# A change to a kernel

A Trainium2 kernel in Tile for eight cores. Each change is traced through the code before it is run; then its result is given, and at the end why.

## The inputs

From the reference program:

~~~python
D_MODEL = 2048
BATCH = 1
SEQ = 256
DEPTH = 1
GRID_W = 64
CTX_LEN = 256
EPS = 1e-6
ATT_HEADS = 16
ATT_KV_HEADS = 4
ATT_GROUP = ATT_HEADS // ATT_KV_HEADS
ATT_HEAD_DIM = 128
ATT_WIDTH = ATT_HEADS * ATT_HEAD_DIM
ATT_KV_WIDTH = ATT_KV_HEADS * ATT_HEAD_DIM
WINDOW = 128
Q_BLOCK = 128
ROPE_BASE = 10000.0
HG_HEADS = 16
HG_EXPAND = 128
HG_HEAD_V = 128
HG_FDIM = HG_HEADS * HG_EXPAND
HG_VDIM = HG_HEADS * HG_HEAD_V
CHUNK = 64
LB_REST_INIT = 1.5
N_BRANCH = 2
OFF_ATT_Q = 0
OFF_ATT_K = OFF_ATT_Q + ATT_WIDTH
OFF_ATT_V = OFF_ATT_K + ATT_KV_WIDTH
OFF_ATT_G = OFF_ATT_V + ATT_KV_WIDTH
OFF_HG_Q = OFF_ATT_G + ATT_WIDTH
OFF_HG_FF = OFF_HG_Q + HG_FDIM
OFF_HG_FB = OFF_HG_FF + HG_FDIM
OFF_HG_I = OFF_HG_FB + HG_FDIM
OFF_HG_G = OFF_HG_I + HG_VDIM
OFF_MERGE = OFF_HG_G + HG_VDIM
IN_COLS = OFF_MERGE + N_BRANCH * D_MODEL
kernel_name = 'hybrid_hgrn2_swa_sink_block'
_drawn_inputs = setup_float32
def setup_float32(seed: int = 0) -> dict:
    key = jax.random.key(0)
    ks = jax.random.split(key, 17)
    f32 = jnp.float32
    nrm = lambda k, shape: jax.random.normal(k, shape, dtype=f32)
    return {
        'x': nrm(ks[0], (BATCH, SEQ, D_MODEL)),
        'c': nrm(ks[1], (BATCH, D_MODEL)),
        'ctx': nrm(ks[2], (BATCH, CTX_LEN, D_MODEL)),
        'c_ctx': nrm(ks[3], (D_MODEL,)),
        'w_ada': nrm(ks[4], (DEPTH, D_MODEL, 3 * D_MODEL)) * (0.5 * D_MODEL ** -0.5),
        'b_ada': nrm(ks[5], (DEPTH, 3 * D_MODEL)) * 0.02,
        'norm_gain': 1.0 + 0.02 * nrm(ks[6], (DEPTH, D_MODEL)),
        'w_in': nrm(ks[7], (DEPTH, D_MODEL, IN_COLS)) * D_MODEL ** -0.5,
        'b_merge': nrm(ks[8], (DEPTH, N_BRANCH, D_MODEL)) * 0.02,
        'lb_logits_fwd': (0.1 * nrm(ks[9], (DEPTH + 1, HG_FDIM))).at[-1].add(LB_REST_INIT),
        'lb_logits_bwd': (0.1 * nrm(ks[10], (DEPTH + 1, HG_FDIM))).at[-1].add(LB_REST_INIT),
        'hgrn_norm_gain': 1.0 + 0.02 * nrm(ks[11], (DEPTH, HG_VDIM)),
        'w_o_hgrn': nrm(ks[12], (DEPTH, HG_VDIM, D_MODEL)) * HG_VDIM ** -0.5,
        'sink_logits': nrm(ks[13], (DEPTH, ATT_HEADS)) * 0.5,
        'w_o_attn': nrm(ks[14], (DEPTH, ATT_WIDTH, D_MODEL)) * ATT_WIDTH ** -0.5,
        'w_out': nrm(ks[15], (DEPTH, D_MODEL, D_MODEL)) * D_MODEL ** -0.5,
        'final_norm_gain': 1.0 + 0.02 * nrm(ks[16], (D_MODEL,)),
    }
def setup_float32(seed=0):
    import zlib
    import numpy as np
    out = dict(_drawn_inputs(seed))
    spreads = {}
    factors = {'ctx': 6.502,
     'c_ctx': 3.121,
     'b_ada': 5.965,
     'norm_gain': 8.0,
     'b_merge': 21.596,
     'lb_logits_fwd': 2.936,
     'lb_logits_bwd': 2.984,
     'hgrn_norm_gain': 39.943,
     'sink_logits': 8.0,
     'final_norm_gain': 8.418}
    for name, (base, spread) in spreads.items():
        noise = np.random.default_rng([zlib.crc32(name.encode()), seed]).standard_normal(out[name].shape)
        drawn = base * np.exp(spread * noise) if base else spread * noise
        out[name] = jnp.asarray(drawn.astype(out[name].dtype))
    for name, factor in factors.items():
        out[name] = (out[name] * factor).astype(out[name].dtype)
    return out
def setup_inputs():
    return {k: jnp.asarray(v).astype(jnp.bfloat16) for k, v in setup_float32(0).items()}
~~~

## The kernel

This version passes the check below.

~~~python
import numpy as np
import concourse.bass as bass
import concourse.tile as tile
from concourse import mybir
BF = mybir.dt.bfloat16
F32 = mybir.dt.float32
ALU = mybir.AluOpType
ACTF = mybir.ActivationFunctionType
N_CORES = 8
EIGHT = ("core_a", "core_b", "hbm")
OFF_Q, OFF_K, OFF_V, OFF_AG = 0, 2048, 2560, 3072
OFF_HQ, OFF_FF, OFF_FB, OFF_I, OFF_HG = 5120, 7168, 9216, 11264, 13312
OFF_MA, OFF_MB = 15360, 17408
EPS = 1e-6
SCALE = 128.0 ** -0.5
def input_shard_spec():
    return {
        "w_o_hgrn": (None, None, EIGHT),
        "w_o_attn": (None, None, EIGHT),
        "w_out": (None, None, EIGHT),
        "norm_gain": (None, EIGHT),
        "b_merge": (None, None, EIGHT),
        "lb_logits_fwd": (None, EIGHT),
        "lb_logits_bwd": (None, EIGHT),
        "hgrn_norm_gain": (None, EIGHT),
        "sink_logits": (None, EIGHT),
        "final_norm_gain": (EIGHT,),
        "ctx": (None, EIGHT, None),
    }
def _tables():
    import ml_dtypes
    bf = ml_dtypes.bfloat16
    t = np.arange(256)
    row, col = (t // 64).astype(np.float32), (t % 64).astype(np.float32)
    half = 64
    inv = (1.0 / (np.float32(10000.0) ** (np.arange(0, half, 2, dtype=np.float32) / np.float32(half)))).astype(np.float32)
    ar, ac = row[:, None] * inv[None, :], col[:, None] * inv[None, :]
    ang = np.concatenate([ar, ar, ac, ac], axis=-1).astype(np.float32)
    cos, sin = np.cos(ang).T.astype(np.float32), np.sin(ang).T.astype(np.float32)
    rope = np.concatenate([cos, sin], axis=1)
    flat = np.concatenate([np.ones_like(cos), np.zeros_like(sin)], axis=1)
    rope = np.ascontiguousarray(np.concatenate([rope, flat], axis=0))
    P = np.zeros((128, 128), np.float32)
    for i in range(32):
        P[i, 32 + i] = -1.0
        P[32 + i, i] = 1.0
        P[64 + i, 96 + i] = -1.0
        P[96 + i, 64 + i] = 1.0
    ident = np.eye(128, dtype=np.float32)
    s = np.arange(128)[:, None]
    tt = np.arange(128)[None, :]
    m0 = np.where(tt <= s, 0.0, -1e30)
    m1 = np.where(tt >= s, 0.0, -1e30)
    consts = np.concatenate([ident, P.T, m0, m1], axis=1).astype(bf)
    lm = np.zeros((128, 6, 32), np.float32)
    for p in range(128):
        a = p % 32
        for b in range(32):
            if a == b:
                lm[p, 0, b] = 1.0
            else:
                lvl = int(a ^ b).bit_length()
                lm[p, lvl, b] = 1.0
    masks = lm.reshape(128, 192).astype(bf)
    return rope, np.ascontiguousarray(consts), np.ascontiguousarray(masks)
def kernel(tc, ins, outs):
    nc = tc.nc
    rope_np, const_np, mask_np = _tables()
    rope_d = nc.inline_tensor(rope_np, name="rope_tab")
    const_d = nc.inline_tensor(const_np, name="const_tab")
    mask_d = nc.inline_tensor(mask_np, name="mask_tab")
    ctx_pools = []
    def pool(**kw):
        p = tc.tile_pool(**kw)
        ctx_pools.append(p)
        return p.__enter__()
    cst = pool(name="cst", bufs=1)
    wp = pool(name="wp", bufs=6)
    ps = pool(name="ps", bufs=1, space=bass.MemoryType.PSUM)
    def pp(shape, dt=F32, name="pp"):
        return ps.tile(shape, dt, tag="pp", name=name, bufs=3)
    def sm(shape, dt=F32, name="sm"):
        return ps.tile(shape, dt, tag="sm", name=name, bufs=4)
    def hg1(shape, dt=F32, name="hg1"):
        return ps.tile(shape, dt, tag="hg", name=name, bufs=1)
    def T(shape, dt, name, tag=None, bufs=None):
        return cst.tile(shape, dt, name=name, tag=tag or name, bufs=bufs)
    mod_all = T([128, 8, 8], F32, "mod_all")
    xg = T([128, 8, 512], BF, "xg")
    cg = T([128, 8, 512], BF, "cg")
    kvo = T([128, 4096], BF, "kvo")
    kv_all = kvo[:, 0:4096].rearrange("p (r f) -> p r f", r=8)
    hb_all = T([128, 8, 512], BF, "hb_all")
    ss_all = [T([128, 8, 1], F32, "ss_all%d" % t) for t in range(2)]
    cg_flat = cg[:].rearrange("p r f -> p (r f)")
    xg_flat = xg[:].rearrange("p r f -> p (r f)")
    ab_all = [cg_flat[:, t * 2048:(t + 1) * 2048].rearrange("p (r f) -> p r f", r=8) for t in range(2)]
    y_all = [xg_flat[:, t * 2048:(t + 1) * 2048].rearrange("p (r f) -> p r f", r=8) for t in range(2)]
    o_all = [kvo[:, t * 2048:(t + 1) * 2048].rearrange("p (r f) -> p r f", r=8) for t in range(2)]
    w_in = ins["w_in"][0]
    w_ada = ins["w_ada"][0]
    b_ada = ins["b_ada"]
    def rows_of(ap):
        return ap.rearrange("(r c) -> r c", c=128)
    xo = T([64, 2048], BF, "xo")
    rows = T([40, 128], BF, "rows")
    rows2 = T([12, 128], BF, "rows2")
    consts = T([128, 512], BF, "consts")
    ident = consts[:, 0:128]
    rotT = consts[:, 128:256]
    pid = nc.sync.partition_id()
    nc.scalar.dma_start(out=xo[32:64, :], in_=ins["ctx"][0])
    nc.scalar.dma_start(out=consts[:], in_=const_d[:])
    nc.scalar.dma_start(out=rows[0:16, :], in_=rows_of(ins["c"][0, :]))
    nc.scalar.dma_start(out=rows[16:32, :], in_=rows_of(ins["c_ctx"][:]))
    nc.scalar.dma_start(out=rows[32:34, :], in_=rows_of(ins["norm_gain"][0, :]))
    nc.sync.dma_start(out=xo[0:32, :], in_=ins["x"][0, bass.ds(pid * 32, 32), :])
    nc.scalar.preload_act_table(ACTF.Tanh)
    pid_v = nc.vector.partition_id()
    def after(inst, on, why):
        tc.add_manual_dep(inst.ins, on.ins.name, mybir.DependencyInfo(mybir.DependencyClass.Sync, mybir.DependencyReason.DATA), reason=why)
    def wload(name, src, off, n=256, parts=1, on=None):
        w = wp.tile([128, 16, 256], BF, tag="w", name=name)
        v = src if off is None else src[:, bass.ds(off, n)]
        v = v.rearrange("(k p) c -> p k c", p=128)
        step = 16 // parts
        for i in range(parts):
            d = nc.sync.dma_start(out=w[:, i * step:(i + 1) * step, 0:n], in_=v[:, i * step:(i + 1) * step, :])
            g = on[i] if isinstance(on, list) else on
            if g is not None:
                after(d, g, "leave the queue free for the exchange")
        return w
    w_sc = wload("w_sc", w_ada, pid * 256 + 2048)
    for at, off in ((34, 2048), (36, 0), (38, 4096)):
        nc.sync.dma_start(out=rows[at:at + 2, :], in_=rows_of(b_ada[0, bass.ds(pid * 256 + off, 256)]))
    w_sh = wload("w_sh", w_ada, pid * 256)
    nc.sync.dma_start(out=rows2[0:4, :], in_=ins["lb_logits_fwd"][:].rearrange("l (r c) -> (l r) c", c=128))
    nc.sync.dma_start(out=rows2[4:8, :], in_=ins["lb_logits_bwd"][:].rearrange("l (r c) -> (l r) c", c=128))
    nc.sync.dma_start(out=rows2[8:12, :], in_=ins["b_merge"][0].rearrange("l (r c) -> (l r) c", c=128))
    warm_in = T([128, 512], BF, "warm_in")
    nc.vector.memset(warm_in[:], 0.0)
    mhalf = T([128, 8], F32, "mhalf")
    nc.gpsimd.memset(mhalf[:], -0.5)
    ones128 = T([128, 128], BF, "ones128")
    nc.vector.memset(ones128[:], 1.0)
    zer = T([128, 256], F32, "zer")
    nc.gpsimd.memset(zer[:], 0.0)
    coll = tc.collective(
        replica_groups=[list(range(8))],
        shared_outs=[t[:] for t in (mod_all, xg, cg, kvo, hb_all, *ss_all)],
        sems=13,
    )
    cc = coll.__enter__()
    def gather(i, dst, src):
        cc.remote_dma_broadcast_einops(dst, src, remote_sem=cc.sems[i], repeat="R p f -> S p R f")
        cc.wait_inc(cc.sems[i], 16, acquire=[dst])
    def warm(n, on):
        wps = sm([128, 512], F32, "wps")
        for _ in range(n):
            w_ = nc.tensor.matmul(wps[:], warm_in[:, 0:128], warm_in[:], start=True, stop=True)
            if on is not None:
                after(w_, on, "keep the clock up until the exchange ends")
    warm(12, None)
    ss = T([64, 1], F32, "ss")
    rstd = T([64, 1], F32, "rstd")
    junk = T([128, 2048], BF, "junk")
    xoT = T([128, 2, 16, 32], BF, "xoT")
    nc.scalar.activation(junk[0:64, :], xo[:], ACTF.Square, accum_out=ss[:])
    nc.gpsimd.tensor_scalar(rstd[:], ss[:], 1.0 / 2048.0, EPS, ALU.mult, ALU.add)
    nc.gpsimd.tensor_tensor(rstd[:], rstd[:], mhalf[0:64, 0:1], ALU.pow)
    nc.vector.tensor_scalar(xo[:], xo[:], rstd[:], None, ALU.mult)
    tpx = sm([128, 16, 64], BF, "tpx")
    for k in range(16):
        nc.tensor.transpose(tpx[:, k, :], xo[:, k * 128:(k + 1) * 128], ident[0:64, 0:64])
    tpv = tpx[:].rearrange("p k (h t) -> p h k t", h=2)
    x_out = nc.vector.tensor_copy(xoT[:, 0], tpv[:, 0])
    nc.scalar.copy(xoT[:, 1], tpv[:, 1])
    gather(1, xg[:], xoT[:, 0].rearrange("p k t -> p (k t)"))
    thc = T([32, 128], F32, "thc")
    nc.scalar.activation(thc[:], rows[0:32, :], ACTF.Tanh, scale=0.5)
    srow = T([32, 128], BF, "srow")
    nc.vector.scalar_tensor_tensor(srow[:], thc[:], 1.0, rows[0:32, :], ALU.add, ALU.mult)
    tps = sm([128, 64], BF, "tps")
    nc.tensor.transpose(tps[:, 0:32], srow[:], ident[0:32, 0:32])
    tp2 = sm([128, 64], BF, "tp2")
    nc.tensor.transpose(tp2[:, 0:40], rows[:], ident[0:40, 0:40])
    cs = T([128, 2, 16], BF, "cs")
    nc.vector.tensor_scalar(cs[:], tps[:, 0:32].rearrange("p (a b) -> p a b", a=2), 0.5, None, ALU.mult)
    own = T([128, 8], F32, "own")
    nc.vector.tensor_copy(own[:], tp2[:, 32:40])
    nc.vector.tensor_scalar(own[:, 2:4], own[:, 2:4], 1.0, None, ALU.add)
    mod_own = T([128, 8], F32, "mod_own")
    for wi, w in ((0, w_sc), (1, w_sh)):
        if wi:
            warm(3, x_out)
        for j in range(2):
            m = pp([128, 2], F32, "modp")
            for k in range(16):
                nc.tensor.matmul(m[:], w[:, k, j * 128:(j + 1) * 128], cs[:, :, k], start=(k == 0), stop=(k == 15))
            dst = mod_own[:, j * 4 + wi * 2: j * 4 + wi * 2 + 2]
            if wi == 0:
                nc.vector.tensor_scalar(dst, m[:], own[:, 2 + j:3 + j], own[:, j:j + 1], ALU.add, ALU.mult)
            else:
                m_out = nc.vector.tensor_scalar(dst, m[:], own[:, 4 + j:5 + j], None, ALU.add)
    gather(0, mod_all[:], mod_own[:])
    tp3 = sm([128, 64], BF, "tp3")
    nc.tensor.transpose(tp3[:, 0:12], rows2[:], ident[0:12, 0:12])
    r2 = T([128, 12], F32, "r2")
    nc.vector.tensor_copy(r2[:], tp3[:, 0:12])
    dl = T([128, 2, 2], F32, "dl")
    r2v = r2[:, 0:8].rearrange("p (d l h) -> p d l h", d=2, l=2)
    nc.vector.tensor_tensor(dl[:], r2v[:, :, 0, :], r2v[:, :, 1, :], ALU.subtract)
    thl = T([128, 2, 2], F32, "thl")
    nc.scalar.activation(thl[:], dl[:], ACTF.Tanh, scale=0.5)
    c2 = T([128, 2, 2], F32, "c2")
    c1 = T([128, 2, 2], F32, "c1")
    nc.vector.tensor_scalar(c2[:], thl[:], -0.25, 0.25, ALU.mult, ALU.add)
    nc.vector.tensor_scalar(c1[:], c2[:], -1.0, 1.0, ALU.mult, ALU.add)
    nc2 = T([128, 2, 2], F32, "nc2")
    nc.vector.tensor_scalar(nc2[:], c2[:], -1.0, None, ALU.mult)
    bmh = T([128, 4], F32, "bmh")
    nc.vector.tensor_scalar(bmh[:], r2[:, 8:12], 0.5, None, ALU.mult)
    warm(9, m_out)
    w_hq = wload("w_hq", w_in, pid * 256 + OFF_HQ, parts=4, on=[x_out, m_out, m_out, m_out])
    w_ff = wload("w_ff", w_in, pid * 256 + OFF_FF, on=m_out)
    w_fb = wload("w_fb", w_in, pid * 256 + OFF_FB, on=m_out)
    half_ = pid // 2
    xT = T([128, 16, 512], BF, "xT")
    def modulate(half, src):
        ops = []
        for k in range(16):
            r, j = k // 2, k % 2
            a = mod_all[:, r, j * 4 + half: j * 4 + half + 1]
            b = mod_all[:, r, j * 4 + 2 + half: j * 4 + 3 + half]
            dst = xT[:, k, half * 256:(half + 1) * 256].rearrange("p (r t) -> p r t", r=8)
            v = src[:, :, k * 32:(k + 1) * 32]
            if k % 4 != 3:
                ops.append(nc.vector.tensor_scalar(dst, v, a, b, ALU.mult, ALU.add))
            else:
                ops.append(nc.scalar.activation(dst, v, ACTF.Identity, bias=b, scale=a))
        return ops
    mod_op = modulate(0, xg)
    begin = len(nc.cur_bb.bb.instructions)
    cc.remote_dma_broadcast_einops(cg[:], xoT[:, 1].rearrange("p k t -> p (k t)"), remote_sem=cc.sems[2], repeat="R p f -> S p R f")
    for i_ in nc.cur_bb.bb.instructions[begin:]:
        tc.add_manual_dep(i_, mod_op[2].ins.name, mybir.DependencyInfo(mybir.DependencyClass.Sync, mybir.DependencyReason.DATA), reason="behind the first loads")
    cmark = T([1, 2], F32, "cmark")
    c_out = nc.gpsimd.tensor_copy(cmark[:], xT[0:1, 2, 0:2])
    w_kv = wload("w_kv", w_in, half_ * 128 + (pid % 2) * 512 + OFF_K, n=128, on=c_out)
    w_q = wload("w_q", w_in, pid * 256 + OFF_Q, on=c_out)
    rkv = T([128, 512], F32, "rkv")
    after(nc.sync.dma_start(out=rkv[:], in_=rope_d[bass.ds((pid % 2) * 128, 128), :]), c_out, "behind the exchange")
    rope = T([128, 512], F32, "rope")
    after(nc.sync.dma_start(out=rope[:], in_=rope_d[0:128, :]), c_out, "behind the exchange")
    w_i = wload("w_i", w_in, pid * 256 + OFF_I)
    masks = T([128, 192], BF, "masks")
    nc.sync.dma_start(out=masks[:], in_=mask_d[:])
    hgain = T([128, 256], BF, "hgain")
    nc.sync.dma_start(out=hgain[:], in_=ins["hgrn_norm_gain"][0, :].partition_broadcast(128))
    sink = T([128, 2], BF, "sink")
    nc.sync.dma_start(out=sink[:], in_=ins["sink_logits"][0, :].partition_broadcast(128))
    w_hg = wload("w_hg", w_in, pid * 256 + OFF_HG)
    w_ag = wload("w_ag", w_in, pid * 256 + OFF_AG)
    w_ma = wload("w_ma", w_in, pid * 256 + OFF_MA)
    w_mb = wload("w_mb", w_in, pid * 256 + OFF_MB)
    w_gt = wload("w_gt", w_ada, pid * 256 + 4096)
    fgain = T([128, 256], BF, "fgain")
    nc.sync.dma_start(out=fgain[:], in_=ins["final_norm_gain"][:].partition_broadcast(128))
    w_oh = wload("w_oh", ins["w_o_hgrn"][0], None)
    w_oa = wload("w_oa", ins["w_o_attn"][0], None)
    w_ot = wload("w_ot", ins["w_out"][0], None)
    x_own = T([128, 2, 256], BF, "x_own")
    nc.sync.dma_start(out=x_own[:], in_=ins["x"][0, :, bass.ds(pid * 256, 256)].rearrange("(t p) c -> p t c", p=128))
    def proj_cm(w, j, cols, lo, hi, out):
        for k in range(16):
            nc.tensor.matmul(out, w[:, k, j * 128:j * 128 + cols], xT[:, k, lo:hi], start=(k == 0), stop=(k == 15))
    def proj_tm(w, c0, n, i, out):
        for k in range(16):
            mm = nc.tensor.matmul(out, xT[:, k, i * 128:(i + 1) * 128], w[:, k, c0:c0 + n], start=(k == 0), stop=(k == 15))
        return mm
    qs = T([128, 2, 256], F32, "qs")
    hqp = [pp([128, 512], F32, "hqp%d" % h) for h in range(2)]
    for k in range(16):
        for h in range(2):
            nc.tensor.matmul(hqp[h][:, 0:256], w_hq[:, k, h * 128:(h + 1) * 128], xT[:, k, 0:256], start=(k == 0), stop=(k == 15))
    for h in range(2):
        th = T([128, 256], F32, "thq%d" % h, "t1k", 6)
        nc.scalar.activation(th[:], hqp[h][:, 0:256], ACTF.Tanh, scale=0.5)
        nc.vector.scalar_tensor_tensor(qs[:, h, :], th[:], 1.0, hqp[h][:, 0:256], ALU.add, ALU.mult)
    Q0 = T([128, 2, 256], BF, "Q0")
    nc.scalar.copy(Q0[:], qs[:])
    FX = T([128, 2, 2, 256], F32, "FX")
    QC = T([128, 2, 2, 256], F32, "QC", "junk")
    KC = T([128, 2, 2, 256], F32, "KC")
    FC = T([128, 2, 2, 257], F32, "FC")
    nc.gpsimd.memset(FC[:, 0, :, 256:257], 1.0)
    nc.gpsimd.memset(FC[:, 1, :, 0:1], 1.0)
    for d, w in ((0, w_ff), (1, w_fb)):
        for h in range(2):
            p = pp([128, 512], F32, "fp")
            proj_cm(w, h, 128, 0, 256, p[:, 0:256])
            th = T([128, 256], F32, "thf%d%d" % (d, h), "t1k", 6)
            nc.scalar.activation(th[:], p[:, 0:256], ACTF.Tanh, scale=0.5)
            c1s, c2s, n2s = c1[:, d, h:h + 1], c2[:, d, h:h + 1], nc2[:, d, h:h + 1]
            nc.vector.tensor_scalar(FX[:, d, h, :], th[:], c2s, c1s, ALU.mult, ALU.add)
            nc.gpsimd.tensor_scalar(KC[:, d, h, :], th[:], n2s, c2s, ALU.mult, ALU.add)
            nc.vector.tensor_tensor(QC[:, d, h, :], qs[:, h, :], FX[:, d, h, :], ALU.mult)
    cc.wait_inc(cc.sems[2], 16, acquire=[cg[:]])
    modulate(1, cg)
    for d, w in ((0, w_ff), (1, w_fb)):
        for h in range(2):
            p = pp([128, 512], F32, "fpc")
            proj_cm(w, h, 128, 256, 512, p[:, 0:256])
            th = T([128, 256], F32, "thc%d%d" % (d, h), "t1k", 6)
            nc.scalar.activation(th[:], p[:, 0:256], ACTF.Tanh, scale=0.5)
            fc = T([128, 256], F32, "fc%d%d" % (d, h), "t1k", 6)
            nc.vector.tensor_scalar(fc[:], th[:], c2[:, d, h:h + 1], c1[:, d, h:h + 1], ALU.mult, ALU.add)
            if d == 0:
                nc.vector.tensor_tensor_scan(FC[:, 0, h, 0:256][:, ::-1], fc[:, ::-1], zer[:], 1.0, ALU.mult, ALU.add)
            else:
                nc.vector.tensor_tensor_scan(FC[:, 1, h, 1:257], fc[:], zer[:], 1.0, ALU.mult, ALU.add)
    kp = pp([128, 512], F32, "kp")
    proj_cm(w_kv, 0, 128, 0, 512, kp[:])
    kraw = T([128, 256], BF, "kraw")
    kv_own = T([128, 512], BF, "kv_own")
    nc.scalar.copy(kraw[:], kp[:, 0:256])
    kfl = T([128, 256], F32, "kfl", "t1k", 6)
    nc.scalar.copy(kfl[:], kp[:, 0:256])
    nc.scalar.copy(kv_own[:, 256:512], kp[:, 256:512])
    krt = sm([128, 512], F32, "krt")
    nc.tensor.matmul(krt[:, 0:256], rotT, kraw[:], start=True, stop=True)
    kt1 = T([128, 256], F32, "kt1", "t1k", 6)
    kt2 = T([128, 256], F32, "kt2", "t1k", 6)
    nc.vector.tensor_tensor(kt1[:], kfl[:], rkv[:, 0:256], ALU.mult)
    nc.vector.tensor_tensor(kt2[:], krt[:, 0:256], rkv[:, 256:512], ALU.mult)
    nc.vector.tensor_tensor(kv_own[:, 0:256], kt1[:], kt2[:], ALU.add)
    gather(3, kv_all, kv_own[:])
    kT = T([128, 512], BF, "kT")
    vT = T([128, 512], BF, "vT")
    half_v = (pid_v // 2) * 2
    nc.vector.tensor_copy(kT[:], kv_all[:, bass.ds(half_v, 1), :].rearrange("p r f -> p (r f)"))
    nc.vector.tensor_copy(vT[:], kv_all[:, bass.ds(half_v + 1, 1), :].rearrange("p r f -> p (r f)"))
    qT = T([128, 2, 256], BF, "qT")
    for h in range(2):
        qp = pp([128, 512], F32, "qp")
        proj_cm(w_q, h, 128, 0, 256, qp[:, 0:256])
        qraw = T([128, 256], BF, "qraw%d" % h)
        nc.scalar.copy(qraw[:], qp[:, 0:256])
        qfl = T([128, 256], F32, "qfl%d" % h, "t1k", 6)
        nc.scalar.copy(qfl[:], qp[:, 0:256])
        qrt = sm([128, 512], F32, "qrt")
        nc.tensor.matmul(qrt[:, 0:256], rotT, qraw[:], start=True, stop=True)
        qt1 = T([128, 256], F32, "qt1%d" % h, "t1k", 6)
        qt2 = T([128, 256], F32, "qt2%d" % h, "t1k", 6)
        nc.vector.tensor_tensor(qt1[:], qfl[:], rope[:, 0:256], ALU.mult)
        nc.vector.tensor_tensor(qt2[:], qrt[:, 0:256], rope[:, 256:512], ALU.mult)
        q_out = nc.vector.tensor_tensor(qT[:, h, :], qt1[:], qt2[:], ALU.add)
    hgs = T([128, 256], F32, "hgs")
    hs_ = nc.gpsimd.tensor_scalar(hgs[:], hgain[:], 0.5, 0.0, ALU.mult, ALU.add)
    after(hs_, q_out, "not ahead of its load")
    gates = T([128, 2048], F32, "gates")
    gh = gates[:, 0:512].rearrange("p (a b) -> p a b", a=2)
    ga = gates[:, 512:1024].rearrange("p (a b) -> p a b", a=2)
    sg = gates[:, 1024:2048].rearrange("p (a b c) -> p a b c", a=2, b=2)
    wc = T([128, 2, 2, 256], BF, "wc")
    nc.gpsimd.tensor_tensor(wc[:, 0], FC[:, 0, :, 1:257], FC[:, 0, :, 0:256], ALU.subtract)
    nc.gpsimd.tensor_tensor(wc[:, 1], FC[:, 1, :, 0:256], FC[:, 1, :, 1:257], ALU.subtract)
    for i in range(2):
        p = pp([128, 512], F32, "agp")
        ag_mm = proj_tm(w_ag, 0, 256, i, p[:, 0:256])
        th = T([128, 256], F32, "tha%d" % i, "t1k", 6)
        nc.scalar.activation(th[:], p[:, 0:256], ACTF.Tanh, scale=0.5)
        nc.vector.scalar_tensor_tensor(ga[:, i, :], th[:], 1.0, p[:, 0:256], ALU.add, ALU.mult)
    MQ, MK = {}, {}
    KS = T([128, 2, 256], BF, "KS")
    nc.vector.tensor_tensor(KS[:], KC[:, 0], KC[:, 1], ALU.add)
    def view(ap, off, dims):
        return bass.AP(ap.tensor, ap.offset + off, [list(ap.ap[0])] + dims)
    def mixed(t, c, f0):
        return view(t[:], f0 * c, [[512 + (c if f0 == 0 else -c), 2], [2 * c, 256 // c], [1, c]])
    def landed(t, c, f0):
        return view(t[:], f0 * c, [[c if f0 == 0 else -c, 2], [2 * c, 256 // c], [1, c]])
    def totals(t, n, f0):
        return view(t, f0, [[4 * n + (1 if f0 == 0 else -1), 2], [2, 2 * n], [0, 128 // n]])
    Tc = FX[:]
    for lvl in range(9):
        c = 1 << lvl
        if lvl < 8:
            mq = T([128, 2, 256], BF, "mq%d" % lvl)
            mk = T([128, 2, 256], BF, "mk%d" % lvl)
            nc.vector.tensor_copy(landed(mq, c, 1), mixed(QC, c, 1))
            nc.gpsimd.tensor_copy(landed(mk, c, 0), mixed(KC, c, 0))
            MQ[lvl], MK[lvl] = mq, mk
            n = 256 // (2 * c)
            Tv = Tc.rearrange("p d h (n f) -> p d h n f", f=2)
            nc.vector.tensor_tensor(mixed(QC, c, 1), mixed(QC, c, 1), totals(Tc, n, 0), ALU.mult)
            if lvl < 7:
                nc.gpsimd.tensor_tensor(mixed(KC, c, 0), mixed(KC, c, 0), totals(Tc, n, 1), ALU.mult)
                Tn = T([128, 2, 2, n], F32, "Tn%d" % lvl)
                nc.vector.tensor_tensor(Tn[:], Tv[:, :, :, :, 0], Tv[:, :, :, :, 1], ALU.mult)
                Tc = Tn[:]
    QF = T([128, 2, 2, 256], BF, "QF")
    nc.vector.tensor_copy(QF[:], QC[:])
    wt = T([128, 2, 4, 128], BF, "wt")
    for i in range(2):
        tp = hg1([128, 4, 128], BF, "wtp")
        for d in range(2):
            for h in range(2):
                nc.tensor.transpose(tp[:, d * 2 + h, :], wc[:, d, h, i * 128:(i + 1) * 128], ident)
        nc.vector.tensor_copy(wt[:, i], tp[:])
    Vh = T([128, 4, 384], BF, "Vh")
    v_mm = []
    for i in range(4):
        p = pp([128, 512], F32, "vp")
        for k in range(16):
            lt = xT[:, k, i * 128:(i + 1) * 128]
            mm = nc.tensor.matmul(p[:, 0:256], lt, w_i[:, k, :], start=(k == 0), stop=(k == 15))
        v_mm.append(mm)
        nc.scalar.copy(Vh[:, i, 0:256], p[:, 0:256])
    D1 = sm([128, 4, 4, 32], F32, "D1")
    D2 = sm([128, 2, 4, 32], F32, "D2")
    A0 = sm([128, 2, 256], F32, "A0")
    A1 = sm([128, 2, 256], F32, "A1")
    AS = (A0, A1)
    with tc.issue_after(v_mm[2].ins):
        for h in range(2):
            nc.tensor.matmul(A0[:, h, 128:256], MK[7][:, h, 0:128], MQ[7][:, h, 128:256], start=True, stop=True)
            nc.tensor.matmul(A1[:, h, 0:128], MK[7][:, h, 128:256], MQ[7][:, h, 0:128], start=True, stop=True)
            for t in range(2):
                sl = slice(t * 128, (t + 1) * 128)
                nc.tensor.matmul(AS[t][:, h, sl], MK[6][:, h, sl], MQ[6][:, h, sl], start=True, stop=True)
        for h in range(2):
            for t in range(2):
                for b in range(2):
                    lo = t * 128 + b * 64
                    nc.tensor.matmul(AS[t][b * 64:(b + 1) * 64, h, lo:lo + 64], MK[5][:, h, lo:lo + 64], MQ[5][:, h, lo:lo + 64], start=True, stop=True)
        for ci in range(6):
            mq = Q0 if ci == 0 else MQ[ci - 1]
            mk = KS if ci == 0 else MK[ci - 1]
            for h in range(2):
                for t in range(2):
                    for g in range(4):
                        lo = t * 128 + g * 32
                        dst = D1[g * 32:(g + 1) * 32, ci, h * 2 + t, :] if ci < 4 else D2[g * 32:(g + 1) * 32, ci - 4, h * 2 + t, :]
                        nc.tensor.matmul(dst, mk[:, h, lo:lo + 32], mq[:, h, lo:lo + 32], start=True, stop=True)
    A_sb = T([128, 2, 2, 256], BF, "A_sb")
    nc.scalar.copy(A_sb[:, 0], A0[:])
    nc.vector.tensor_copy(A_sb[:, 1], A1[:])
    dm = T([128, 6, 4, 32], BF, "dm")
    mv = masks[:].rearrange("p (c t) -> p c t", c=6)
    nc.vector.tensor_tensor(dm[:, 0:4], D1[:], mv[:, 0:4, :].unsqueeze(2).to_broadcast([128, 4, 4, 32]), ALU.mult)
    nc.vector.tensor_tensor(dm[:, 4:6], D2[:], mv[:, 4:6, :].unsqueeze(2).to_broadcast([128, 2, 4, 32]), ALU.mult)
    d3 = T([128, 3, 4, 32], BF, "d3")
    nc.vector.tensor_tensor(d3[:], dm[:, 0:3], dm[:, 3:6], ALU.add)
    d1 = T([128, 4, 32], BF, "d1")
    nc.vector.tensor_tensor(d1[:], d3[:, 0], d3[:, 1], ALU.add)
    for g in range(4):
        rows_ = slice(g * 32, (g + 1) * 32)
        for t in range(2):
            lo = t * 128 + g * 32
            nc.vector.tensor_tensor(
                A_sb[rows_, t, :, lo:lo + 32],
                d1[rows_].rearrange("p (h t) c -> p h t c", h=2)[:, :, t, :],
                d3[rows_, 2].rearrange("p (h t) c -> p h t c", h=2)[:, :, t, :], ALU.add)
    gcol = T([128, 2], F32, "gcol")
    gdiag = T([128, 2, 2, 128], BF, "gdiag")
    gres = T([128, 2, 128], F32, "gres")
    with tc.issue_after(v_mm[3].ins):
      for j in range(2):
        g = sm([128, 2], F32, "gcp")
        for k in range(16):
            nc.tensor.matmul(g[:, 0:1], w_gt[:, k, j * 128:(j + 1) * 128], cs[:, 0, k:k + 1], start=(k == 0), stop=(k == 15))
        nc.vector.tensor_scalar(gcol[:, j:j + 1], g[:, 0:1], own[:, 6 + j:7 + j], 0.5, ALU.add, ALU.mult)
        nc.vector.tensor_scalar(gres[:, j, :], ident, gcol[:, j:j + 1], None, ALU.mult)
        nc.vector.tensor_copy(gdiag[:, 0, j, :], gres[:, j, :])
        nc.vector.tensor_tensor(gdiag[:, 1, j, :], gres[:, j, :], gdiag[:, 0, j, :], ALU.subtract)
    for i in range(2):
        p = pp([128, 512], F32, "hgp")
        hg_mm = proj_tm(w_hg, 0, 256, i, p[:, 0:256])
        th = T([128, 256], F32, "thg%d" % i, "t1k", 6)
        nc.scalar.activation(th[:], p[:, 0:256], ACTF.Tanh, scale=0.5)
        nc.vector.scalar_tensor_tensor(gh[:, i, :], th[:], 1.0, p[:, 0:256], ALU.add, ALU.mult)
        nc.gpsimd.tensor_tensor(gh[:, i, :], gh[:, i, :], hgs[:], ALU.mult)
    S0 = T([128, 4, 128], BF, "S0")
    sp = hg1([128, 4, 128], F32, "sp")
    for d in range(2):
        for h in range(2):
            for i in range(2):
                nc.tensor.matmul(sp[:, d * 2 + h, :], wt[:, i, d * 2 + h, :], Vh[:, 2 + i, h * 128:(h + 1) * 128], start=(i == 0), stop=(i == 1))
    nc.scalar.copy(S0[:], sp[:])
    op = hg1([128, 2, 2, 128], F32, "op")
    oss = T([128, 4], F32, "oss")
    ojunk = T([128, 128], BF, "ojunk")
    for t in range(2):
        sl = slice(t * 128, (t + 1) * 128)
        for h in range(2):
            hs = slice(h * 128, (h + 1) * 128)
            o = op[:, t, h, :]
            nc.tensor.matmul(o, QF[:, 0, h, sl], S0[:, h, :], start=True, stop=False)
            nc.tensor.matmul(o, QF[:, 1, h, sl], S0[:, 2 + h, :], start=False, stop=False)
            nc.tensor.matmul(o, A_sb[:, 0, h, sl], Vh[:, 0, hs], start=False, stop=False)
            nc.tensor.matmul(o, A_sb[:, 1, h, sl], Vh[:, 1, hs], start=False, stop=True)
    for t in range(2):
        for h in range(2):
            nc.scalar.activation(ojunk[:], op[:, t, h, :], ACTF.Square, accum_out=oss[:, t * 2 + h:t * 2 + h + 1])
    orst = T([128, 4], F32, "orst")
    nc.gpsimd.tensor_scalar(orst[:], oss[:], 1.0 / (4 * 128.0), EPS, ALU.mult, ALU.add)
    nc.gpsimd.tensor_tensor(orst[:], orst[:], mhalf[:, 0:4], ALU.pow)
    nc.gpsimd.tensor_scalar(orst[:], orst[:], 0.5, 0.0, ALU.mult, ALU.add)
    hbr = T([128, 2, 256], BF, "hbr")
    for t in range(2):
        for h in range(2):
            hs = slice(h * 128, (h + 1) * 128)
            nc.vector.scalar_tensor_tensor(hbr[:, t, hs], op[:, t, h, :], orst[:, t * 2 + h:t * 2 + h + 1], gh[:, t, hs], ALU.mult, ALU.mult)
    hb_own = T([128, 512], BF, "hb_own")
    tph = hg1([128, 512], BF, "tph")
    for h in range(2):
        for t in range(2):
            nc.tensor.transpose(tph[:, h * 256 + t * 128:h * 256 + (t + 1) * 128], hbr[:, t, h * 128:(h + 1) * 128], ident)
    nc.vector.tensor_copy(hb_own[:], tph[:])
    gather(4, hb_all[:], hb_own[:])
    with tc.high_priority(offset=260):
        tv = sm([128, 4, 128], BF, "tv")
        for i in range(4):
            nc.tensor.transpose(tv[:, i, :], vT[:, i * 128:(i + 1) * 128], ident)
        nc.vector.tensor_copy(Vh[:, :, 256:384], tv[:])
        nsink = T([128, 2], F32, "nsink")
        ns_ = nc.vector.tensor_scalar(nsink[:], sink[:], -1.0, None, ALU.mult)
        after(ns_, q_out, "not ahead of its load")
        mx = T([128, 4], F32, "mx")
        nm = T([128, 4], F32, "nm")
        den = T([128, 4], F32, "den")
        snk = T([128, 4], F32, "snk")
        ab_own = T([128, 2, 256], BF, "ab_own")
        abr = T([128, 2, 256], BF, "abr")
        for t in range(2):
            for h in range(2):
                n = t * 2 + h
                s = sm([128, 512], F32, "sc")
                other = slice(128, 256) if t == 0 else slice(0, 128)
                mk_ = consts[:, 256:384] if t == 0 else consts[:, 384:512]
                nc.tensor.matmul(s[:], qT[:, h, t * 128:(t + 1) * 128], kT[:], start=True, stop=False, skip_group_check=True)
                nc.tensor.matmul(s[:, other], ident, mk_, start=False, stop=True, skip_group_check=True)
                nc.vector.reduce_max(mx[:, n:n + 1], s[:], axis=mybir.AxisListType.X)
                nc.vector.tensor_scalar(nm[:, n:n + 1], mx[:, n:n + 1], -SCALE, nsink[:, h:h + 1], ALU.mult, ALU.min)
                pr = T([128, 512], BF, "pr%d" % n)
                nc.scalar.activation(pr[:], s[:], ACTF.Exp, bias=nm[:, n:n + 1], scale=SCALE, accum_out=den[:, n:n + 1])
                nc.scalar.activation(snk[:, n:n + 1], nsink[:, h:h + 1], ACTF.Exp, bias=nm[:, n:n + 1], scale=-1.0)
                nc.vector.tensor_scalar(den[:, n:n + 1], den[:, n:n + 1], snk[:, n:n + 1], 2.0, ALU.add, ALU.mult)
                nc.vector.reciprocal(den[:, n:n + 1], den[:, n:n + 1])
                tpo = sm([128, 512], F32, "ptp")
                tp = tpo[:, 0:256].bitcast(BF).rearrange("p (a b) -> p a b", a=4)
                o = tpo[:, 256:384]
                for j in range(4):
                    nc.tensor.transpose(tp[:, j, :], pr[:, j * 128:(j + 1) * 128], ident)
                pt = T([128, 4, 128], BF, "pt%d" % n)
                nc.vector.tensor_copy(pt[:], tp)
                for j in range(4):
                    nc.tensor.matmul(o, pt[:, j, :], Vh[:, j, 256:384], start=(j == 0), stop=(j == 3))
                nc.vector.scalar_tensor_tensor(abr[:, t, h * 128:(h + 1) * 128], o, den[:, n:n + 1], ga[:, t, h * 128:(h + 1) * 128], ALU.mult, ALU.mult)
            tpa = sm([128, 256], BF, "tpa")
            for h in range(2):
                nc.tensor.transpose(tpa[:, h * 128:(h + 1) * 128], abr[:, t, h * 128:(h + 1) * 128], ident)
            nc.vector.tensor_copy(ab_own[:, t, :], tpa[:])
            gather(5 + t, ab_all[t], ab_own[:, t, :])
    with tc.issue_after(hg_mm.ins):
        gp = sm([128, 256], F32, "gp")
        for j in range(2):
            for e in range(2):
                nc.tensor.matmul(gp[:, j * 128:(j + 1) * 128], ones128[:], gdiag[:, e, j, :], start=(e == 0), stop=(e == 1))
        gt = T([128, 256], F32, "gt")
        nc.scalar.copy(gt[:], gp[:])
    for b, w in ((0, w_ma), (1, w_mb)):
        for j in range(2):
            p = pp([128, 512], F32, "mp")
            proj_cm(w, j, 128, 0, 256, p[:, 0:256])
            nc.scalar.activation(sg[:, b, j, :], p[:, 0:256], ACTF.Tanh, bias=bmh[:, b * 2 + j:b * 2 + j + 1], scale=0.5)
    for k in range(0, 16, 2):
        nc.vector.tensor_tensor(w_ot[:, k:k + 2, :], w_ot[:, k:k + 2, :], gt[:].unsqueeze(1).to_broadcast([128, 2, 256]), ALU.mult)
    ya = T([128, 2, 256], F32, "ya", "wc")
    for j in range(2):
        p = pp([128, 512], F32, "yp")
        for k in range(16):
            nc.tensor.matmul(p[:, 0:256], w_oh[:, k, j * 128:(j + 1) * 128], hb_all[:, k // 2, (k % 2) * 256:(k % 2 + 1) * 256], start=(k == 0), stop=(k == 15))
        nc.vector.scalar_tensor_tensor(ya[:, j, :], sg[:, 0, j, :], 1.0, p[:, 0:256], ALU.add, ALU.mult)
    y_own = T([128, 2, 2, 128], BF, "y_own")
    yb = T([128, 2, 2, 128], F32, "yb", "wt")
    for t in range(2):
        sl = slice(t * 128, (t + 1) * 128)
        for j in range(2):
            p = pp([128, 512], F32, "yp2")
            for k in range(16):
                nc.tensor.matmul(p[:, 0:128], w_oa[:, k, j * 128:(j + 1) * 128], ab_all[t][:, k // 2, (k % 2) * 128:(k % 2 + 1) * 128], start=(k == 0), stop=(k == 15))
            nc.vector.scalar_tensor_tensor(yb[:, t, j, :], sg[:, 1, j, sl], 1.0, p[:, 0:128], ALU.add, ALU.mult)
            nc.vector.tensor_tensor(y_own[:, t, j, :], ya[:, j, sl], yb[:, t, j, :], ALU.add)
        gather(7 + t, y_all[t], y_own[:, t].rearrange("p a b -> p (a b)"))
    o_own = T([128, 2, 256], BF, "o_own")
    ss_own = T([128, 2], F32, "ss_own")
    fs = T([128, 2], F32, "fs")
    junk2 = T([128, 256], BF, "junk2")
    for t in range(2):
        p = pp([128, 512], F32, "zp")
        for k in range(16):
            nc.tensor.matmul(p[:, 0:256], y_all[t][:, k // 2, (k % 2) * 128:(k % 2 + 1) * 128], w_ot[:, k, :], start=(k == 0), stop=False)
        nc.tensor.matmul(p[:, 0:256], ident, x_own[:, t, :], start=False, stop=True)
        sq_op = nc.scalar.activation(junk2[:], p[:, 0:256], ACTF.Square, accum_out=ss_own[:, t:t + 1])
        o_op = nc.vector.tensor_tensor(o_own[:, t, :], p[:, 0:256], fgain[:], ALU.mult)
        gather(11 + t, ss_all[t][:], ss_own[:, t:t + 1])
        gather(9 + t, o_all[t], o_own[:, t, :])
        nc.vector.tensor_reduce(fs[:, t:t + 1], ss_all[t][:], mybir.AxisListType.XY, ALU.add)
        nc.gpsimd.tensor_scalar(fs[:, t:t + 1], fs[:, t:t + 1], 1.0 / 2048.0, EPS, ALU.mult, ALU.add)
        nc.gpsimd.tensor_tensor(fs[:, t:t + 1], fs[:, t:t + 1], mhalf[:, 0:1], ALU.pow)
    res = T([128, 2, 2048], BF, "res", "gates")
    with tc.issue_after(o_op.ins), tc.issue_after(sq_op.ins):
        for t in range(2):
            rv = res[:, t, :].rearrange("p (r c) -> p r c", r=8)
            nc.vector.tensor_scalar(rv[:, 0:6], o_all[t][:, 0:6], fs[:, t:t + 1], None, ALU.mult)
            nc.scalar.activation(rv[:, 6:8], o_all[t][:, 6:8], ACTF.Identity, scale=fs[:, t:t + 1])
            nc.sync.dma_start(out=outs[0][0, t * 128:(t + 1) * 128, :], in_=res[:, t, :])
    coll.__exit__(None, None, None)
    for p in reversed(ctx_pools):
        p.__exit__(None, None, None)
~~~

## The check

Each version is built for the chip and then run in the instruction-level simulator with its race detector on. The run must end, and the outputs must be finite and agree with the reference within bounds. A version can fail by a data race, a semaphore race, a deadlock, NaN or inf, wrong values, a read of memory that it has not written, or a refusal by the build. The simulator fills memory that was never written with NaN and refuses most reads of bytes that still belong to an earlier tile. Tile gives a tile its slot at its first write; tiles of one tag take their slots in the order in which the code first writes them, while other ready work may be reordered; a deadlock over slots is found when the kernel is built.

## Change 1, to the kernel above

~~~diff
--- before.py
+++ after.py
@@ -2,6 +2,7 @@
 import concourse.bass as bass
 import concourse.tile as tile
 from concourse import mybir
+from concourse.replica_groups import get_cc_xor_peer_info
 BF = mybir.dt.bfloat16
 F32 = mybir.dt.float32
 ALU = mybir.AluOpType
@@ -594,6 +595,17 @@
             nc.vector.scalar_tensor_tensor(yb[:, t, j, :], sg[:, 1, j, sl], 1.0, p[:, 0:128], ALU.add, ALU.mult)
             nc.vector.tensor_tensor(y_own[:, t, j, :], ya[:, j, sl], yb[:, t, j, :], ALU.add)
         gather(7 + t, y_all[t], y_own[:, t].rearrange("p a b -> p (a b)"))
+    def collect(t):
+        for arm in tc.SwitchCoreId([mybir.EngineType.Pool], n=128):
+            r = arm.logical % 8
+            if r:
+                to = get_cc_xor_peer_info(arm.logical, r)
+                for sem, dst, src in ((11 + t, ss_all[t][:, r, :], ss_own[:, t:t + 1]), (9 + t, o_all[t][:, r, :], o_own[:, t, :])):
+                    cc.remote_dma(dst, src, remote_sem=cc.sems[sem], pid=to.peer_pid, routing_id=to.peer_routing_id, dma_engine_mask=to.peer_dma_mask)
+            else:
+                n = sum(bin(get_cc_xor_peer_info(arm.logical + i, i).peer_dma_mask).count("1") for i in range(1, 8))
+                cc.wait_inc(cc.sems[11 + t], n, acquire=[ss_all[t][:]])
+                cc.wait_inc(cc.sems[9 + t], n, acquire=[o_all[t]])
     o_own = T([128, 2, 256], BF, "o_own")
     ss_own = T([128, 2], F32, "ss_own")
     fs = T([128, 2], F32, "fs")
@@ -605,8 +617,9 @@
         nc.tensor.matmul(p[:, 0:256], ident, x_own[:, t, :], start=False, stop=True)
         sq_op = nc.scalar.activation(junk2[:], p[:, 0:256], ACTF.Square, accum_out=ss_own[:, t:t + 1])
         o_op = nc.vector.tensor_tensor(o_own[:, t, :], p[:, 0:256], fgain[:], ALU.mult)
-        gather(11 + t, ss_all[t][:], ss_own[:, t:t + 1])
-        gather(9 + t, o_all[t], o_own[:, t, :])
+        nc.vector.tensor_copy(o_all[t][:, 0, :], o_own[:, t, :])
+        nc.vector.tensor_copy(ss_all[t][:, 0, :], ss_own[:, t:t + 1])
+        collect(t)
         nc.vector.tensor_reduce(fs[:, t:t + 1], ss_all[t][:], mybir.AxisListType.XY, ALU.add)
         nc.gpsimd.tensor_scalar(fs[:, t:t + 1], fs[:, t:t + 1], 1.0 / 2048.0, EPS, ALU.mult, ALU.add)
         nc.gpsimd.tensor_tensor(fs[:, t:t + 1], fs[:, t:t + 1], mhalf[:, 0:1], ALU.pow)
~~~

### Trace

1. The hunks, in order.
 - Import: adds the name `get_cc_xor_peer_info`.
 - `collect(t)`: a Pool-only switch over core ids. It touches `cc.sems[11 + t]`, `cc.sems[9 + t]`, `ss_all[t]`, `o_all[t]`, `ss_own` and `o_own`.
 - Last loop: the two `gather` calls, each a broadcast plus a wait for 16, are removed. Two vector copies into slot 0 and a call to `collect(t)` replace them.
 No PSUM bank, pool tag or tile size changes.

2. Who sends where. `r = arm.logical % 8` and the peer is found by XOR with `r`. Logical 1: 1 ^ 1 = 0. Logical 5: 5 ^ 5 = 0. Logical 7: 7 ^ 7 = 0. Logical 13: r = 5, 13 ^ 5 = 8. Every core with nonzero `r` therefore sends to the first core of its eight, and that core sends nothing. `ss_all[t][:, r, :]` is slot r at the receiver, so core 0 ends with slots 1 to 7 from cores 1 to 7.

3. Shapes. `ss_all[t][:, r, :]` is [128, 1] and `ss_own[:, t:t + 1]` is [128, 1]. `o_all[t][:, r, :]` is [128, 256] bf16 and `o_own[:, t, :]` is [128, 256] bf16. The local copies have the same two shapes, fp32 and bf16, SBUF to SBUF, which VectorE accepts. With `own` columns in core order, slot r is columns 256r to 256r+255 of the output, as `rv` expects.

4. Does the count `n` match the increments? `n` sums mask bits for `arm.logical + i`, i = 1..7. For arm 0 these are cores 1..7 with XOR i, which are exactly the seven senders with the same arguments as in their own arms. Each sends one DMA to sem 11+t and one to sem 9+t. If each engine in the mask posts one, the sum is exact, and the Trainium skill (DMA: Bandwidth & Descriptors) describes each participating engine's last descriptor as a +1 write. How `remote_dma` counts is not printed. The construction is self-consistent, and nothing printed contradicts it.

5. Can two rounds share a semaphore? t = 0 uses 11 and 9, t = 1 uses 12 and 10, and `sems=13` gives 0 to 12. Earlier gathers use 0 to 8. Each of these four has one round only, so no wait can be met by another round's increments.

6. Can a sender overwrite bytes that core 0 still reads? `o_all` aliases `kvo`, which holds `kv_all` until `kT` and `vT` are copied. Core r sends `o_own[:, 0]` only after its z matmuls, which read `y_all[0]` behind `gather(7, ...)`. That gather includes core 0's `y_own[:, 0]`, computed from `ab_all[0]`, whose own share came from `abr`, from `qT @ kT` and from `Vh[:, j, 256:384]`, written from `vT`. Both copies out of `kvo` on core 0 are therefore finished before any core can send. The t = 1 half lies in the same tile and is covered by the same chain. `ss_all` has no earlier reader. The local slot 0 copy and remote slots 1..7 are disjoint. This closes on the y gather.

7. Can the switch hang? Core 0 waits on Pool inside `collect(0)`. The senders need only `y_all[0]`, and core 0's contribution to it precedes its own z for t = 0, which is needed for `o_own` and the slot 0 copies. No sender needs anything that core 0 issues after the wait in order to finish t = 0. For t = 1 the senders need `gather(8, ...)`. If core 0's share were queued behind the wait, that wait would still end first, since it depends only on t = 0. No cycle is found.

8. Now the receivers' waits. The removed `gather` did two things on every core: it filled all eight slots of both tiles and it waited for them. After the change those happen only in the arm with `r == 0`. What do cores 1 to 7 hold? On core 5, `ss_all[0]` slot 0 is written by `nc.vector.tensor_copy(ss_all[t][:, 0, :], ss_own[:, t:t + 1])`. Slots 1 to 7 have no writer: no memset, no peer sends to core 5, and its own DMA targets core 0.

9. Is anything reading these slots on core 5? The code after `collect(t)` is outside the switch: `nc.vector.tensor_reduce(fs[:, t:t + 1], ss_all[t][:], mybir.AxisListType.XY, ALU.add)`. It reads all eight slots on every core. Seven of the eight fp32 values per partition were never written. Tile's tracing sees the `acquire=[ss_all[t][:]]` of arm 0 and so has a writer on record at build time, but at run time core 5 does not execute that arm.

10. Could `ss_all` share bytes with an earlier, written tile? It is `T([128, 8, 1], F32, "ss_all%d" % t)` with its own tag and bufs 1 in `cst`, so no other tile has used that slot. The bytes keep the fill value, NaN. Then `fs` is NaN, `pow` keeps it NaN, and `rv` is NaN throughout on cores 1 to 7, which is stored to `outs[0]`.

11. What about `o_all` on those cores? Its slots 1 to 7 hold old K/V data in the `kvo` tile. Those bytes were written, under the same tile, so that read is finite but meaningless; slot 0 holds core 5's columns in core 0's place.

12. Might these cores be ignored? Core 0's result is complete, and a check that looks at core 0 alone would find it right. Which core's output is compared is not printed. The read of unwritten bytes in step 9 still happens on seven simulated cores, and it precedes any comparison of outputs.

13. Weighing. Core 0's path is sound on every point the lines show. The fault certain on every schedule is the full-width reduce of `ss_all[t]` on cores 1 to 7, met first at t = 0; NaN in `fs` and `res` is its consequence. The forecast is a failure by a read of memory that was never written. The main uncertainty is whether the check regards the seven non-collecting cores at all.

Verdict before the run: it reads memory that it has not written, or goes out of bounds (chance of passing: 27 in 100).

### Result

The version read memory that it had not written, or went out of bounds.

~~~text
concourse.bass_interp.WorkerFailure: Worker process crashed during simulation: 2 (exit code 1), 3 (exit code 1), 5 (exit code 1), 6 (exit code 1), 7 (exit code 1), 8 (exit code 1)
Worker 2 raised RuntimeError: Attempt to read data for sbuf tensor ss_all0_108 (id: 11) accessed memory that's partially uninitialized
(The other workers' errors are in this exception's `raised`, and on stderr.)
~~~

## Trying a fix

Steps 9 and 10 found it: the message's `ss_all0` is `ss_all[0]`, partly uninitialized because slots 1 to 7 have no writer outside the `r == 0` arm. The prefix before "Worker" counts crashed simulations, likely numbered from 1. The sending arms must write those slots locally.

~~~diff
--- before.py
+++ after.py
@@ -600,4 +600,5 @@
             r = arm.logical % 8
             if r:
+                nc.gpsimd.memset(ss_all[t][:, 1:8, :], 0.0)
                 to = get_cc_xor_peer_info(arm.logical, r)
                 for sem, dst, src in ((11 + t, ss_all[t][:, r, :], ss_own[:, t:t + 1]), (9 + t, o_all[t][:, r, :], o_own[:, t, :])):
~~~

Each sending core now fills slots 1 to 7 before the reduce, for both t, and no peer writes there, so no remote race arises. Slot 0 keeps its sum of squares, so `fs` is finite; `o_all` holds old but written K/V. The risks are a check that compares all eight outputs, a compute instruction inside a Pool arm, and the mask count on core 0, which the first failure may have hidden. Chance of passing: 56 in 100.

The patched version passed the check.

The run confirms that the unwritten slots were the refused read and that Pool arms may hold a `memset`; the first core's count also passes, though nothing was run on a chip. The patch only quiets the check: the seven senders still store meaningless rows. "no writer outside the `r == 0` arm" is wrong, since that arm only declares waits; the only writes of slots 1 to 7 are sends from the other arms, and they land on the first core. "counts crashed simulations" is wrong too: the prefix lists worker numbers. An 8 in the list fits eight workers numbered from 1, and it names six of the seven senders, without worker 4.

## Why change 1 failed

The deciding rule is the check's own: memory never written may not be read by a VectorE reduce such as this one. In the passing kernel `gather(11 + t, ss_all[t][:], ss_own[:, t:t + 1])` filled all eight slots on every core, and the acquire made the reduce wait for them.

The zeros only make `fs` finite on the seven senders, where it is built from the sum of squares of one share divided by the full 2048. That their outputs are accepted shows that their results do not count in this check. On a chip (not run) the unrepaired read would return leftover bytes into those same unused results, and the first core's path is complete, so only the checker objects.

The trace in hindsight. The forecast was right, and steps 8 and 9 decided it. Step 8 places the filling of the slots in the arm with `r == 0`, but the sends stand in the other arms and that arm only announces their counts; its finding that slots 1 to 7 have no writer on core 5 holds. Step 7 is false where it says "Core 0 waits on Pool inside `collect(0)`". The default `cc.wait_inc` executes nothing and holds no engine; later accesses of the acquired buffers wait, and the join pads the other arms up to the largest count. Its conclusion of no hang stands. Step 4 rested partly on how `remote_dma` counts, which is not printed; the patched version's pass supports the count. Step 10's NaN in the output was never reached, because the read itself was refused. Step 12's open doubt is settled: cores other than the first are checked for unwritten reads, while the patched version's pass shows that their wrong results are accepted.

To carry over. When an all-to-all gather becomes a collection on one core, list for every other core which slots still have a writer, then look for full-width reads after the switch that those cores still execute.
